# A change to a kernel

A Trainium2 kernel in raw Bass. Each change is traced through the code before it is run; then its result is given, and at the end why.

## The inputs

From the reference program:

~~~python
D_MODEL = 1024
BATCH = 1
SEQ = 1024
DEPTH = 2
DEC_BATCH = 1
DEC_SEQ = 64
PAST_LEN = 128
CHUNK = 64
PLE_DIM = 256
ALPHA = (2 * DEPTH) ** 0.25
BETA = (8 * DEPTH) ** -0.25
NORM_EPS = 1e-5
A_WIDTH = D_MODEL // 2
A_BLOCKS = 8
A_BLOCK_DIM = A_WIDTH // A_BLOCKS
A_CONV = 4
A_C = 8.0
B_HEADS = 4
B_HEAD_DIM = 128
B_WIDTH = B_HEADS * B_HEAD_DIM
B_CONV = 4
C_HEAD_DIM = 64
C_WIDTH = D_MODEL // 2
C_HEADS = C_WIDTH // C_HEAD_DIM
C_DECAY_LORA = 64
C_AAA_LORA = 64
C_GATE_LORA = 128
C_LNX_EPS = 64e-5
C_PROJ = 3 * C_WIDTH + C_DECAY_LORA + C_AAA_LORA + C_GATE_LORA
D_HEADS = 4
D_Q_LORA = 384
D_KV_LORA = 256
D_NOPE = 128
D_ROPE = 64
D_V = 128
D_WIDTH = D_HEADS * D_V
D_PROJ = D_Q_LORA + D_KV_LORA + D_ROPE
MLA_SCALE = (D_NOPE + D_ROPE) ** -0.5
ROPE_THETA = 10000.0
Q_BLOCK = 128
D_FF = 2816
FFN_CONV = 3
IN0 = 2 * A_WIDTH + 4 * B_WIDTH + 2 * B_HEADS
IN1 = C_PROJ + D_PROJ
kernel_name = 'hybrid_streaming_encoder_step'
~~~

The reference program's inputs, by name, type and shape:

~~~text
x_prompt: float32 [1, 1024, 1024]
x_sample: float32 [1, 64, 1024]
state_a_conv: float32 [1, 3, 512]
state_a_h: float32 [1, 512]
state_b_conv: float32 [1, 3, 1536]
state_b_s: float32 [1, 4, 128, 128]
state_c_shift: float32 [1, 1, 1792]
state_c_s: float32 [1, 8, 64, 64]
cache_d_ckv: float32 [1, 128, 256]
cache_d_krope: float32 [1, 128, 64]
state_ffn_conv: float32 [2, 1, 2, 5632]
p_prompt: float32 [2, 1, 1024, 256]
p_sample: float32 [2, 1, 64, 256]
w_in0: float32 [1024, 3080]
a_conv_w: float32 [4, 512]
a_conv_b: float32 [512]
a_w_r: float32 [8, 64, 64]
a_b_r: float32 [512]
a_w_i: float32 [8, 64, 64]
a_b_i: float32 [512]
a_lambda: float32 [512]
b_conv_w: float32 [4, 1536]
b_a_log: float32 [4]
b_dt_bias: float32 [4]
b_norm_g: float32 [128]
w_out0: float32 [1024, 1024]
w_in1: float32 [1024, 2496]
c_mu: float32 [1792]
c_w0: float32 [512]
c_w2: float32 [64, 512]
c_a0: float32 [512]
c_a2: float32 [64, 512]
c_g2: float32 [128, 512]
c_k_k: float32 [512]
c_k_a: float32 [512]
c_r_k: float32 [8, 64]
c_lnx_g: float32 [512]
c_lnx_b: float32 [512]
d_qa_g: float32 [384]
d_w_qb: float32 [384, 768]
d_kva_g: float32 [256]
d_w_kvb: float32 [256, 1024]
w_out1: float32 [1024, 1024]
ln_mix_g: float32 [2, 1024]
ln_mix_b: float32 [2, 1024]
ffn_w_up: float32 [2, 1024, 5632]
ffn_conv_w: float32 [2, 3, 5632]
ffn_conv_b: float32 [2, 5632]
ffn_w_down: float32 [2, 2816, 1024]
ln_ffn_g: float32 [2, 1024]
ln_ffn_b: float32 [2, 1024]
ple_w_gate: float32 [2, 1024, 1024]
ple_b_gate: float32 [2, 1024]
ple_w_proj: float32 [2, 256, 1024]
~~~

## The kernel

This version passes the check below. Parts that the changes do not touch are left out, as marked.

~~~python
def _np():
    import numpy as np
    return np
def column_plan():
    names = [("a_conv_w0", 4), ("a_conv_w1", 4), ("a_conv_w2", 4), ("a_conv_w3", 4)]
    plan, at = {}, 0
    for name, n in [("conv0_w0", 16), ("conv0_w1", 16), ("conv0_w2", 16), ("conv0_w3", 16), ("conv0_b", 16),
                    ("a_b_r", 4), ("a_b_i", 4), ("a_lambda", 4), ("b_norm_g", 1), ("c_mu", 14), ("c_w0", 4), ("c_a0", 4),
                    ("c_k_k", 4), ("c_k_a", 4), ("c_r_k", 4), ("c_lnx_g", 4), ("c_lnx_b", 4), ("d_qa_g", 3), ("d_kva_g", 2)]:
        plan[name] = at
        at += n
    for layer in range(2):
# ... lines 13 to 18 left out
    plan, at = {}, 0
# ... lines 20 to 27 left out
    plan, at = {}, 0
# ... lines 29 to 33 left out
def lay_out(inp):
# ... lines 35 to 74 left out
    w1 = a["w_in1"]
# ... lines 76 to 113 left out
    sp, nsmall = small_plan()
# ... lines 115 to 178 left out
    for at in (3, 0):
        out.append(rows(conv[:, 0:4], at, 3))
    for at in (1, 0):
        out.append(rows(h, at, 1)[0])
    for at in (3, 0):
# ... lines 184 to 186 left out
    for at in (1, 0):
# ... lines 188 to 193 left out
    for at in (2, 0):
        out.append(np.stack([rows(f[:, i * 44:(i + 1) * 44], at, 2) for i in range(2)]))
    return tuple(out)
def build(nc, io, NU):
# ... lines 198 to 206 left out
    sp_, NSMALL = small_plan()
# ... lines 208 to 212 left out
    with ctx:
# ... lines 214 to 221 left out
        SMALL = sb("SMALL", [128, NSMALL])
# ... lines 223 to 231 left out
        PS = ctx.enter_context(nc.psum_tensor("PS", [128, 8, 512], F32))
        def at(name, shape, offset, dt=F32):
            assert offset % 32 == 0
            n = 4
            for x in shape[1:]:
                n *= x
            assert offset + n <= SLAB, (name, offset + n, SLAB)
            return nc.alloc_sbuf_tensor_at(name, shape, dt, offset=base + offset)
# ... lines 240 to 294 left out
        def room(name, shape, dt=F32):
            t, n = at(name, shape, place[0], dt), 4
            for x in shape[1:]:
                n *= x
            place[0] += -(-n // 32) * 32
            return t
        def both(name, *shape):
            return [room("%s%d" % (name, p), [128, *shape]) for p in range(2)]
        LORA = room("LORA", [128, 2, 512])
        WG = room("WG", [128, 2, NT])
        RKV, PREP, BG, NORM = both("RKV", 3, NT), both("PREP", 4, NT), both("BG", 2, NT), both("NORM", NT)
# ... lines 306 to 323 stand in the diff
        place[0] = behind_states
        BGL, SQC, INC = both("BGL", 2, NT), both("SQC", NT), both("INC", NT)
        def small(name, n, first=0):
            return SMALL[:, sp_[name] + first:sp_[name] + first + n]
        IDENT, ONES, UPPER = small("identity", 128), small("ones", 128), small("upper", 128)
# ... lines 329 to 385 left out
        e_pe, e_act, e_dve, f_mean, f_var, f_act, f_dve = [sem(x) for x in (
            "e_pe", "e_act", "e_dve", "f_mean", "f_var", "f_act", "f_dve")]
        f_in = [sem("f_in0"), sem("f_in1")]
        c_ready, lora_in, c_state_in, c_state_set, c_state_out = [sem(x) for x in (
            "c_ready", "lora_in", "c_state_in", "c_state_set", "c_state_out")]
        c_in, c_pe, c_act, c_dve, c_pool = [[sem("%s%d" % (x, p)) for p in range(2)] for x in (
# ... lines 392 to 402 left out
            def at(self, i, name):
                return i * self.count + self.index[name] + 1
# ... lines 405 to 411 left out
        def level_mask(l):
            return small("level", 128, 128 * l)
        G_ACT = Stages("staged", "exps", "ko", "vb", *["w%d" % l for l in range(1, 7)], "v_new", "out")
        def heads_of(x):
            if x.shape[1] == 4:
                return x.unsqueeze(2).to_broadcast([128, 4, 128])
            return x.unsqueeze(1).to_broadcast([128, 4, 128])
        def per_head(bank):
            return PS[:, bank, :].rearrange("p (h n) -> p h n", h=4)
# ... lines 421 to 433 left out
                self.n, self.i = self.start + self.per * count, None
        def banks(slot, width=BW):
            return PS[:, 4 * slot:4 * slot + 4, 0:width]
# ... lines 437 to 444 stand in the diff
                self.count = len(names)
# ... lines 446 to 458 stand in the diff
        F_ACT = Stages("square", "ln", "inv", "affine", "hi")
        F_DVE = Stages("centred", "scaled", "plus", "gated", "lo")
        C_POOL = ChunkStages("a", "b", "v")
        C_SAMPLE = (0, 8)
        def is_sample(j):
            return isinstance(j[0], int) and j == C_SAMPLE
        def starts_set(j):
            return isinstance(j[0], int) and j == (0, 0)
        def is_first(j, p):
            return isinstance(j[0], int) and j == (0, 0) and p == 0
        def other(j, p):
            return (j[0], j[1] - 1) if p == 0 else j
        def chunk_columns(j, p):
            if is_sample(j):
# ... lines 473 to 492 left out
        def stacked(p, n, half):
            return PS[:, 4 * p + n, 256 * half:256 * half + 256].rearrange("p (m n) -> p m n", m=4)
        def pairs_of(x, n=64):
            return x.unsqueeze(1).to_broadcast([x.shape[0], 4, n])
        def half(h):
            return slice(64 * h, 64 * h + 64)
        PAIR_ID, PAIR_ONES = small("pair_identity", 64), small("pair_ones", 128)
# ... lines 500 to 528 left out
        def _(sp):
            sp.dma_start(COL[:, :], io["columns"]).then_inc(params_in, 16)
            sp.dma_start(SMALL[:, :], io["small"]).then_inc(params_in, 16)
            for k in range(8):
                sp.dma_start(X32[:, k, :], io["x"][:, k, :]).then_inc(x_in, 16)
            for s in range(2):
                sp.dma_start(RAW[:, s, :], io["units"][s]).then_inc(raw_in[s], 16)
            def load_units(first, last):
                with sp.Fori(first, last) as i:
                    for s in range(2):
                        sp.wait_ge(unit_split, 2 * i + s - 1)
                        sp.dma_start(RAW[:, s, :], io["units"][ds(2 * i + s, 1), :, :].rearrange("a p n -> p (a n)"))\
                          .then_inc(raw_in[s], 16)
            load_units(1, OUT_UNIT[1] // 2 + 2)
            sp.wait_ge(a_hi, 73)
            sp.dma_start(WG[:, :, :], CROW[12:14, :, :].rearrange("k p n -> p k n")).then_inc(e_wg, 16)
            sp.dma_start(LORA[:, :, :], io["w_lora"]).then_inc(lora_in, 16)
            def load_rows(m):
                sp.dma_start(RKV[m % 2][:, :, :], CROW[0:12, :, :].rearrange("(k m) p n -> m p k n", m=4)[m])\
# ... lines 548 to 550 left out
            for m in range(4):
                sp.wait_ge(e_dve, E_DVE.at(m, "bonus") - 1)
                sp.wait_ge(e_act, E_ACT.at(m, "g") - 1)
                sp.dma_start(PROW.rearrange("(k m) p n -> m p k n", m=4)[m], PREP[m % 2][:, :, :]).then_inc(e_out[m % 2], 16)
                sp.dma_start(BROW.rearrange("(k m) p n -> m p k n", m=4)[m], BG[m % 2][:, :, :]).then_inc(e_out[m % 2], 16)
                if m < 2:
                    load_rows(m + 2)
            for p in range(2):
                sp.wait_ge(e_out[p], 64)
            def load_tokens(p, columns):
                for first, rows_of in ((0, CROW[0:4]), (4, CROW[8:12]), (8, PROW)):
# ... lines 562 to 568 stand in the diff
                for p in range(2):
                    sp.wait_ge(c_pool[p], C_POOL.at((i, 0), "v"))
                    sp.wait_ge(c_dve[p], C_DVE.at((i, 0), "rs"))
                    load_tokens(p, chunk_columns((i, 1), p))
# ... lines 573 to 579 stand in the diff
                sp.dma_start(BGL[m % 2][:, :, :], BROW.rearrange("(k m) p n -> m p k n", m=4)[m]).then_inc(f_in[m % 2], 16)
            load_units(OUT_UNIT[1] // 2 + 2, NU // 2)
            sp.wait_ge(kept_ready, 1)
            sp.dma_start(io["kept"], KEPT[:, :]).then_inc(outs_done, 16)
            sp.wait_ge(outs_done, 16)
        @block.gpsimd
        def _(pool):
            ZERO = EPS[:, 3:4]
            def zeros(h):
                return EPS[half(h), 3:4].unsqueeze(2).to_broadcast([64, 4, 64])
            pool.wait_ge(eps_set, 4)
            def split_units(first, last):
                with pool.Fori(first, last) as i:
                    for s in range(2):
                        pool.wait_ge(raw_in[s], 16 * i + 16)
                        pool.wait_ge(unit_done, 2 * i + s + 1)
                        nc.gpsimd.tensor_tensor(WHI[:, s, :], RAW[:, s, :], ZERO.to_broadcast([128, 1024]), ALU.add)\
                            .then_inc(hi_split, 1)
                        pool.wait_ge(hi_split, 2 * i + s + 1)
                        nc.gpsimd.tensor_tensor(WLO[:, s, :], RAW[:, s, :], WHI[:, s, :], ALU.subtract)\
                          .then_inc(unit_split, 1)
            split_units(0, OUT_UNIT[1] // 2 + 1)
            def c_step(name, j, p):
                if name != "prep1":
                    return
                pool.wait_ge(c_dve[p], C_DVE.at(j, "as"))
                for h in range(2):
                    last = nc.gpsimd.tensor_tensor(A_B[p][half(h), :, half(h)], ARI[p][half(h), :, 0:64], zeros(h), ALU.add)
                last.then_inc(c_pool[p], 1)
                pool.wait_ge(c_dve[p], C_DVE.at(j, "bs"))
                for h in range(2):
                    last = nc.gpsimd.tensor_tensor(B_B[p][half(h), :, half(h)], B_S[p][half(h), :, :], zeros(h), ALU.add)
                last.then_inc(c_pool[p], 1)
                for h in range(2):
                    last = nc.gpsimd.tensor_tensor(V_B[p][half(h), :, half(h)], CIN[p][half(h), 4:8, :], zeros(h), ALU.add)
                last.then_inc(c_pool[p], 1)
            pool.wait_ge(c_ready, 1)
# ... lines 617 to 619 left out
        def _(pe):
# ... lines 621 to 662 left out
            def by_head(bank, lhs, rhs, start=True, stop=True):
                for h in range(4):
                    last = nc.tensor.matmul(PS[:, bank, 128 * h:128 * h + 128], lhs[:, h, :], rhs[:, h, :],
                                            start=start, stop=stop)
                return last
# ... lines 668 to 671 left out
            def prepare(i, p):
# ... lines 673 to 677 left out
                by_head(b + 1, KT[p], KT[p]).then_inc(s, 1)
                by_head(b + 2, KT[p], QT[p]).then_inc(s, 1)
# ... lines 680 to 682 left out
                pe.wait_ge(gdn_dve[p], G_DVE.at(i, "m0"))
                turned(b + 1, LM[p]).then_inc(s, 1)
            def level(l, i, p):
                s, b = gdn_pe[p], 4 * p
                pe.wait_ge(gdn_dve[p], G_DVE.at(i, "m%d" % l))
                by_head(b + 1, LM[p], TT[p]).then_inc(s, 1)
                pe.wait_ge(gdn_act[p], G_ACT.at(i, "w%d" % l))
                by_head(b + 2, TA[p], WW[p]).then_inc(s, 1)
                if l < 6:
                    by_head(b + 3, WW[p], TA[p]).then_inc(s, 1)
            def carry(i, p, before, state):
# ... lines 694 to 696 left out
                by_head(b, KT[p], state).then_inc(s, 1)
                pe.wait_ge(gdn_dve[p], G_DVE.at(i, "r"))
                by_head(b + 1, TT[p], RR[p]).then_inc(s, 1)
# ... lines 700 to 705 left out
                by_head(b + 3, KO[p], VN[p]).then_inc(s, 1)
# ... lines 707 to 881 left out
            def back(i, hh, n):
# ... lines 883 to 886 left out
                nc.tensor.transpose(PS[:, 7, 0:nq], OB[0:nq, g, :], IDENT[0:nq, 0:nq]).then_inc(a_back, 1)
# ... lines 888 to 899 left out
            def c_blocks(out, lhs, rhs, more=()):
                terms = [(lhs, rhs)] + list(more)
                for m in range(4):
                    for n, (l, r) in enumerate(terms):
                        last = nc.tensor.matmul(out[:, m, :], l[:, m, :], r if len(r.shape) == 2 else r[:, m, :],
                                                start=n == 0, stop=n == len(terms) - 1)
                return last
            def c_step(name, j, p):
# ... lines 908 to 922 stand in the diff
                    last.then_inc(s, 1)
# ... lines 924 to 964 stand in the diff
                                            start=True, stop=True)
                return last
            whole = slice(0, 128)
# ... lines 968 to 970 left out
            for m in range(4):
                if m:
                    pe.wait_ge(e_act, E_ACT.at(m - 1, "ln") - 1)
                e_product(m, 0, LORA[0:64, 0, 128 * m:128 * m + 128], WG[:, 0, :], half(0)).then_inc(e_pe, 1)
                if m:
                    pe.wait_ge(e_dve, E_DVE.at(m - 1, "bonus") - 1)
                e_product(m, 1, LORA[64:128, 0, 128 * m:128 * m + 128], WG[:, 0, :], half(1)).then_inc(e_pe, 1)
                pe.wait_ge(e_act, E_ACT.at(m, "w") - 1)
                e_product(m, 2, LORA[:, 1, 128 * m:128 * m + 128], WG[:, 1, :], whole).then_inc(e_pe, 1)
                pe.wait_ge(e_act, E_ACT.at(m, "square") - 1)
                e_product(m, 3, PAIR_ONES, NORM[m % 2], whole).then_inc(e_pe, 1)
                pe.wait_ge(e_dve, E_DVE.at(m, "rkk") - 1)
# ... lines 983 to 989 stand in the diff
                        pe.wait_ge(f_dve, F_DVE.at(m - 1, "centred") - 1)
                    for n in range(NB):
# ... lines 992 to 1003 left out
        def _(act):
# ... lines 1005 to 1050 left out
            act.dma_start(RGW[:, :, :, :], io["w_gates"]).then_inc(gates_in, 16)
# ... lines 1052 to 1094 left out
            act.dma_start(SS[:, :, :], io["s_b"]).then_inc(state_in, 16)
# ... lines 1096 to 1119 left out
            def level(l, i, p):
                act.wait_ge(gdn_pe[p], G_PE.at(i, "w%d" % l))
                nc.scalar.activation(WW[p][:, :, :], per_head(4 * p + 1), ACT.Copy).then_inc(gdn_act[p], 1)
            def carry(i, p, n=128):
# ... lines 1124 to 1126 left out
                nc.scalar.activation(VN[p][:, :, :], per_head(b + 1), ACT.Copy).then_inc(s, 1)
                act.wait_ge(gdn_pe[p], G_PE.at(i, "o"))
                nc.scalar.activation(OT[:, :, ds(t0, n)], per_head(b + 2)[:, :, 0:n], ACT.Copy).then_inc(s, 1)
# ... lines 1130 to 1142 left out
            act.dma_start(io["s_b_p"], SP[:, :, :]).then_inc(state_out, 16)
            act.wait_ge(gdn_dve[0], G_DVE.before(5))
            act.dma_start(io["s_b_s"], SS[:, :, :]).then_inc(state_out, 16)
# ... lines 1146 to 1148 left out
            act.dma_start(XR[:, :, :], io["x"]).then_inc(x_back, 16)
# ... lines 1150 to 1202 left out
            def layer_end(l):
# ... lines 1204 to 1211 left out
                act.dma_start(P32[:, :, :], io["p"][l]).then_inc(p_in, 16)
# ... lines 1213 to 1257 left out
            act.dma_start(ROPE[:, :, :], io["rope"]).then_inc(mla_in, 16)
            act.dma_start(CCK[:, :, :], io["cache_ckv"]).then_inc(cache_in, 16)
            act.dma_start(KRR[:, NT:NK], io["cache_krope"]).then_inc(kr_cache_in, 16)
# ... lines 1261 to 1276 left out
            act.dma_start(io["ckv"], CR[:, :, :]).then_inc(c_out, 16)
            act.wait_ge(kr_done, 1)
            act.dma_start(io["krope"], KRR[0:64, 0:NT]).then_inc(kr_out, 16)
# ... lines 1280 to 1339 left out
            def c_step(name, j, p):
                s = c_act[p]
                level = int(name[1:]) if name[0] in "wt" else 0
                if name == "prep0":
                    act.wait_ge(c_dve[p], C_DVE.at(j, "scan"))
                    nc.scalar.activation(PX[p][:, :, 1:65], CIN[p][:, 12:16, :], ACT.Exp, scale=-DECAY).then_inc(s, 1)
                    nc.scalar.activation(PI_S[p][:, :, :], CIN[p][:, 12:16, :], ACT.Exp, scale=DECAY).then_inc(s, 1)
                elif name == "prep2":
                    act.wait_ge(c_pe[p], C_PE.at(j, "bg"))
                    act.wait_ge(c_dve[p], C_DVE.at(j, "rb"))
                    for h in range(2):
                        last = nc.scalar.activation(BT_B[p][half(h), :, half(h)], per_head(4 * p + 3)[half(h), :, 64:128],
                                                    ACT.Copy, scale=-1.0)
                    last.then_inc(s, 1)
                    act.wait_ge(c_dve[p], C_DVE.at(j, "rk"))
                    for h in range(2):
                        last = nc.scalar.activation(
                            KT_B[p][half(h), :, half(h)].rearrange("p (b m) n -> p b m n", b=2),
                            k_group(p)[half(h), :, :].rearrange("p b (m n) -> p b m n", m=2)[:, :, :, 128:192], ACT.Copy)
# ... lines 1359 to 1395 stand in the diff
            nc.scalar.activation(WG[:, 1, :], WG[:, 1, :], ACT.Sigmoid).then_inc(wg_ready, 1)
            for m in range(4):
                p = m % 2
# ... lines 1399 to 1414 left out
            act.wait_ge(c_ready, 1)
# ... lines 1416 to 1426 left out
            for m in range(4):
                act.wait_ge(f_dve, F_DVE.at(m, "centred") - 1)
                nc.scalar.activation(SQC[m % 2][:, :], CO[:, m, :], ACT.Square).then_inc(f_act, 1)
# ... lines 1430 to 1437 stand in the diff
            act.wait_ge(gate_added, 20)
            act.dma_start(io["y"], Y[:, :, :]).then_inc(y_out, 16)
            act.wait_ge(y_out, 16)
            act.wait_ge(kr_out, 16)
        @block.vector
        def _(dve):
# ... lines 1444 to 1447 left out
            for k in range(8):
                dve.wait_ge(xh_ready, k + 1)
                nc.vector.tensor_tensor(XL[:, k, :], X32[:, k, :], XH[:, k, :], ALU.subtract).then_inc(xl_ready, 1)
            dve.wait_ge(params_in, 32)
            step(nc.vector.tensor_copy(WBAH[:, :], small("w_beta_alpha", 64)))
            nc.vector.tensor_tensor(WBAL[:, :], small("w_beta_alpha", 64), WBAH[:, :], ALU.subtract).then_inc(ba_split, 1)
            with dve.Fori(0, 8) as i:
                step.enter(i, 10)
                for s in range(2):
                    dve.wait_ge(slot_act, 2 * i + s + 7)
                    step(nc.vector.tensor_copy(U0[:, s, S0 - 3:S0],
                                               SMALL[:, ds(sp_["hist_conv0"] + 6 * i + 3 * s, 3)]))
# ... lines 1460 to 1466 left out
                    nc.vector.scalar_tensor_tensor(y, U0[:, s, 1:NT - 3], col_at("conv0_w0", 2 * i + s), y,
                                                   ALU.mult, ALU.add).then_inc(conv_done, 1)
# ... lines 1469 to 1487 left out
            for m in range(4):
# ... lines 1489 to 1508 left out
                nc.vector.tensor_tensor(XL[:, m, 4:NT], MIX[0][:, 4:NT], XH[:, m, 4:NT], ALU.subtract).then_inc(rg_vec, 1)
# ... lines 1510 to 1518 left out
            def prepare(i, p):
# ... lines 1520 to 1522 left out
                nc.vector.tensor_tensor(LM[p][:, :, :], heads_of(UPPER), heads_of(GB[:, ds(g0, 4)]), ALU.mult).then_inc(s, 1)
# ... lines 1524 to 1531 left out
                nc.vector.tensor_tensor(DB[p][:, :, :], per_head(b + 1), DB[p][:, :, :], ALU.mult).then_inc(s, 1)
                step(nc.vector.tensor_tensor(DA[p][:, :, :], DA[p][:, :, :], heads_of(UPPER), ALU.mult))
                dve.wait_ge(gdn_pe[p], G_PE.at(i, "qk"))
                nc.vector.tensor_tensor(DA[p][:, :, :], per_head(b + 2), DA[p][:, :, :], ALU.mult).then_inc(s, 1)
                nc.vector.tensor_tensor(QT[p][:, :, :], QT[p][:, :, :], EG[p][:, :, :], ALU.mult).then_inc(s, 1)
                dve.wait_ge(s, G_DVE.at(i, "lower"))
                nc.vector.tensor_tensor(LM[p][:, :, :], DB[p][:, :, :], heads_of(level_mask(0)), ALU.mult).then_inc(s, 1)
                dve.wait_ge(s, G_DVE.at(i, "m0"))
                nc.vector.tensor_tensor(TA[p][:, :, :], heads_of(IDENT), LM[p][:, :, :], ALU.subtract)
                dve.wait_ge(gdn_pe[p], G_PE.at(i, "m_turned"))
                nc.vector.tensor_tensor(TT[p][:, :, :], heads_of(IDENT), per_head(b + 1), ALU.subtract).then_inc(s, 1)
                dve.wait_ge(s, G_DVE.at(i, "t0"))
                nc.vector.tensor_tensor(LM[p][:, :, :], DB[p][:, :, :], heads_of(level_mask(1)), ALU.mult).then_inc(s, 1)
            def level(l, i, p):
                s, b = gdn_dve[p], 4 * p
                dve.wait_ge(gdn_pe[p], G_PE.at(i, "tt%d" % l))
                nc.vector.tensor_tensor(TT[p][:, :, :], TT[p][:, :, :], per_head(b + 2), ALU.subtract).then_inc(s, 1)
                if l < 6:
                    dve.wait_ge(gdn_pe[p], G_PE.at(i, "ta%d" % l))
                    nc.vector.tensor_tensor(TA[p][:, :, :], TA[p][:, :, :], per_head(b + 3), ALU.subtract).then_inc(s, 1)
                    nc.vector.tensor_tensor(LM[p][:, :, :], DB[p][:, :, :], heads_of(level_mask(l + 1)), ALU.mult)\
                      .then_inc(s, 1)
            def carry(i, p, state):
# ... lines 1555 to 1559 left out
                nc.vector.tensor_tensor(RR[p][:, :, :], RR[p][:, :, :], VB[p][:, :, :], ALU.add).then_inc(s, 1)
# ... lines 1561 to 1564 left out
                nc.vector.tensor_tensor(state[:, :, :], state[:, :, :], per_head(b + 3), ALU.add).then_inc(s, 1)
# ... lines 1566 to 1588 left out
            def o_lo(h):
                dve.wait_ge(xh_ready, 12 + h + 1)
                nc.vector.tensor_tensor(XL[:, 4 + h, :], OT[:, h, :], XH[:, 4 + h, :], ALU.subtract).then_inc(mix_ready[0], 1)
# ... lines 1592 to 1601 left out
            def norm(n):
                dve.wait_ge(ln_mean, 1 + n)
                for k in range(8):
                    nc.vector.scalar_tensor_tensor(rows(Y[:, k, :]), banks(0), -1 / 1024, rows(Y[:, k, :]),
                                                   ALU.mult, ALU.add).then_inc(ln_sub, 1)
# ... lines 1607 to 1658 left out
            def layer_end(l):
# ... lines 1660 to 1666 left out
                with dve.Fori(0, 4) as i:
                    for s in range(2):
                        dve.wait_ge(unit_done, 2 * i + s + first + 3)
                        nc.vector.scalar_tensor_tensor(
                            rows(Y[:, ds(2 * i + s, 1), :].rearrange("p a n -> p (a n)")),
                            rows(XR[:, ds(2 * i + s, 1), :].rearrange("p a n -> p (a n)")), ALPHA, banks(s),
                            ALU.mult, ALU.add).then_inc(out_read, 1)
# ... lines 1674 to 1692 left out
                for j in range(2):
                    nc.vector.tensor_tensor(PL[:, j, :], P32[:, j, :], PH[:, j, :], ALU.subtract).then_inc(p_split, 1)
                norm(2 * l + 1)
                with dve.Fori(0, 4) as i:
                    step.enter(i, 2)
                    for s in range(2):
# ... lines 1699 to 1704 left out
                        nc.vector.tensor_tensor(y, y, SG[s][:, :], ALU.add).then_inc(gate_added, 1)
                step.leave(4)
            layer_end(0)
            for k in range(8):
                dve.wait_ge(x_hi, k + 1)
                nc.vector.tensor_tensor(XL[:, k, :], Y[:, k, :], XH[:, k, :], ALU.subtract).then_inc(x_lo, 1)
            gaps(x_lo, 8, in_ready)
            dve.wait_ge(x_out, 16)
            with dve.Fori(0, 7) as i:
                step.enter(i, 10)
                for s in range(2):
# ... lines 1716 to 1722 left out
                    nc.vector.scalar_tensor_tensor(DX[:, s, 4:NT], DX[:, s, 4:NT], col_at("c_mu", 2 * i + s), U1[:, s, 4:NT],
                                                   ALU.mult, ALU.add).then_inc(shifted, 1)
# ... lines 1725 to 1733 left out
            nc.vector.tensor_tensor(CL[:, :, NT:NK], CCK[:, :, :], CH[:, :, NT:NK], ALU.subtract).then_inc(m_lo, 1)
            for j in range(5):
# ... lines 1736 to 1738 left out
                nc.vector.tensor_tensor(l, x, h, ALU.subtract).then_inc(m_lo, 1)
            def rotate(out, x, slot, tmp, done):
                step(nc.vector.tensor_tensor(rows(tmp), banks(slot), rows(ROPE[:, 1, :]), ALU.mult))
                step(nc.vector.tensor_tensor(out, x, ROPE[:, 0, :], ALU.mult))
                nc.vector.tensor_tensor(out, out, tmp, ALU.add).then_inc(done, 1)
# ... lines 1744 to 1774 left out
            def low_out(i, hh, n):
# ... lines 1776 to 1779 left out
                nc.vector.tensor_tensor(XL[:, m, t0:t0 + own].rearrange("p a n -> p (a n)"), PS[:, 7, 0:own],
                                        XH[:, m, t0:t0 + own].rearrange("p a n -> p (a n)"), ALU.subtract).then_inc(a_hi, 1)
            order = [(hh, n) for hh in range(2) for n in range(STEPS)]
            with dve.Fori(0, 2) as i:
                step.enter(i, 2 * 9 * 2)
                top(i, 0, 0)
                for x, (hh, n) in enumerate(order):
                    if x + 1 < len(order):
                        top(i, *order[x + 1])
                    keys2(i, hh, n)
# ... lines 1790 to 1800 stand in the diff
                r, k, kk, kka = [CIN[p][:, n:n + 4, :] for n in (0, 8, 16, 20)]
                if name == "prep0":
                    dve.wait_ge(c_in[p], 48 * j[0] + 48 + 48 * j[1])
                    decay = CIN[p][:, 12:16, :].rearrange("p m n -> p (m n)")
                    nc.vector.tensor_tensor_scan(decay, RUN[:, :], decay, 0.0, ALU.mult, ALU.add).then_inc(s, 1)
                elif name == "prep1":
                    dve.wait_ge(c_act[p], C_ACT.at(j, "pi"))
                    nc.vector.tensor_tensor(ARI[p][:, :, 0:64], kk, PX[p][:, :, 0:64], ALU.mult).then_inc(s, 1)
                    nc.vector.tensor_tensor(B_S[p][:, :, :], kka, PI_S[p][:, :, :], ALU.mult).then_inc(s, 1)
                    for h in range(2):
                        last = nc.vector.tensor_tensor(K_B[p][half(h), :, half(h)], k[half(h), :, :],
                                                       PI_S[p][half(h), :, :], ALU.mult)
                    last.then_inc(s, 1)
                    nc.vector.tensor_tensor(ARI[p][:, :, 64:128], r, PX[p][:, :, 1:65], ALU.mult).then_inc(s, 1)
                elif name == "prep2":
                    dve.wait_ge(c_pe[p], C_PE.at(j, "l"))
                    level_blocks(0, p).then_inc(s, 1)
                    dve.wait_ge(s, C_DVE.at(j, "lm0"))
                    nc.vector.tensor_tensor(TA_B[p][:, :, :], heads_of(IDENT), LM_B[p][:, :, :], ALU.subtract).then_inc(s, 1)
                    dve.wait_ge(c_pe[p], C_PE.at(j, "bg"))
                    upper = small("pair_upper", 64)
                    nc.vector.scalar_tensor_tensor(RB_S[p][:, :, :], per_head(4 * p + 3)[:, :, 0:64], -1.0, pairs_of(upper),
                                                   ALU.mult, ALU.mult).then_inc(s, 1)
                    for h in range(2):
                        strict = small("pair_strict", 64)[half(h), :].unsqueeze(1).unsqueeze(1).to_broadcast([64, 2, 2, 64])
                        last = nc.vector.tensor_tensor(
                            AK_B[p][half(h), :, half(h)].rearrange("p (b m) n -> p b m n", b=2),
                            k_group(p)[half(h), :, :].rearrange("p b (m n) -> p b m n", m=2)[:, :, :, 0:64], strict, ALU.mult)
                    last.then_inc(s, 1)
                    nc.vector.tensor_tensor(
                        RK_S[p][:, :, :].rearrange("p (b m) n -> p b m n", b=2),
                        k_group(p).rearrange("p b (m n) -> p b m n", m=2)[:, :, :, 64:128],
# ... lines 1833 to 1867 stand in the diff
                p = m % 2
                r, k, v = [RKV[p][:, n, :] for n in range(3)]
                kk, k2, kka, x = PREP[p][:, KKR, :], PREP[p][:, K2R, :], PREP[p][:, KKAR, :], NORM[p][:, :]
# ... lines 1871 to 1875 left out
                nc.vector.scalar_tensor_tensor(k2, kka, -1.0, k, ALU.add, ALU.mult).then_inc(e_dve, 1)
                dve.wait_ge(e_dve, E_DVE.at(m, "k2a") - 1)
                nc.vector.scalar_tensor_tensor(k2, k2, col("c_k_a", m), k, ALU.mult, ALU.add).then_inc(e_dve, 1)
# ... lines 1879 to 1883 left out
                dve.wait_ge(e_pe, E_PE.at(m, "bonus") - 1)
                nc.vector.tensor_tensor(rows(BG[p][:, BONUSR, :]), banks((5 * m + 4) % 2), rows(v), ALU.mult).then_inc(e_dve, 1)
            for p in range(2):
# ... lines 1887 to 1893 stand in the diff
                nc.vector.memset(PX[p][:, :, 0:1], 1.0)
                nc.vector.tensor_copy(ARI[p][:, :, 128:192], pairs_of(PAIR_ID))
            nc.vector.memset(CO[:, :, 0:S0], 0.0)
            nc.vector.memset(CO[:, :, S0 + 64:P0], 0.0)
            nc.vector.engine_nop().then_inc(c_ready, 1)
            dve.wait_ge(c_ready, 1)
            run_chunks(dve, c_step)
            for m in range(4):
                o = CO[:, m, :]
                dve.wait_ge(f_mean, m + 1)
                nc.vector.scalar_tensor_tensor(rows(o), banks(0), -1 / 64, rows(o), ALU.mult, ALU.add).then_inc(f_dve, 1)
# ... lines 1905 to 1908 left out
                nc.vector.tensor_tensor(o, o, BGL[m % 2][:, BONUSR, :], ALU.add).then_inc(f_dve, 1)
# ... lines 1910 to 1912 left out
                nc.vector.tensor_tensor(XL[:, m, :], o, XH[:, m, :], ALU.subtract).then_inc(f_dve, 1)
# ... lines 1914 to 1917 left out
def kernel(**inputs):
# ... lines 1919 to 1923 left out
    arrays, io = {}, {}
    for name, v in lay_out(inputs).items():
        arrays["in_" + name] = v
        io[name] = nc.dram_tensor("in_" + name, v.shape, mybir.dt.float32, kind="ExternalInput").ap()
    for name, shape in outputs().items():
        io[name] = nc.dram_tensor("out_" + name, shape, mybir.dt.float32, kind="ExternalOutput").ap()
# ... lines 1930 to 1932 left out
~~~

## The check

Each version is built for the chip and then run in the instruction-level simulator with its race detector on. The run must end, and the outputs must be finite and agree with the reference within bounds. A version can fail by a data race, a semaphore race, a deadlock, NaN or inf, wrong values, a read of memory that it has not written, or a refusal by the build. The simulator fills memory that was never written with NaN and refuses most reads of bytes that still belong to an earlier tile.

## Change 1, to the kernel above

~~~diff
--- before.py
+++ after.py
@@ -306,18 +306,16 @@
         K2R, SIGR, KKR, KKAR, BONUSR, GR = 0, 1, 2, 3, 0, 1
         place[0] = AR
         RUN = room("RUN", [128, 256])
-        MS = [room("MS%d" % n, [128, 4, 64]) for n in range(2)]
-        MB = room("MB", [128, 4, 128])
+        MB = [room("MB%d" % n, [128, 4, 128]) for n in range(2)]
         behind_states = place[0]
         CIN = both("CIN", 24, 64)
-        A_B, B_B, K_B, V_B, LM_B, W_B, TA_B, AK_B, BT_B, KT_B, VT_B = [both(x, 4, 128) for x in (
-            "A_B", "B_B", "K_B", "V_B", "LM_B", "W_B", "TA_B", "AK_B", "BT_B", "KT_B", "VT_B")]
+        A_B, B_B, K_B, V_B, LM_B, W_B, TA_B, TT_B, AK_B, BT_B, KT_B, VT_B = [both(x, 4, 128) for x in (
+            "A_B", "B_B", "K_B", "V_B", "LM_B", "W_B", "TA_B", "TT_B", "AK_B", "BT_B", "KT_B", "VT_B")]
         ARI = both("ARI", 4, 192)
-        B_S, PI_S, TT_S, W_S, RB_S, RK_S, V_S = [both(x, 4, 64) for x in (
-            "B_S", "PI_S", "TT_S", "W_S", "RB_S", "RK_S", "V_S")]
+        B_S, PI_S, RB_S, RK_S = [both(x, 4, 64) for x in ("B_S", "PI_S", "RB_S", "RK_S")]
         PX = both("PX", 4, 65)
-        TT_B, U_B, X_S, U_S = V_B, K_B, W_S, B_S
-        ZEROED = [x[p] for x in (A_B, B_B, K_B, V_B, LM_B, W_B, AK_B, BT_B, KT_B, VT_B) for p in range(2)] + [MB]
+        U_B, X_B = K_B, W_B
+        ZEROED = [x[p] for x in (A_B, B_B, K_B, V_B, AK_B, BT_B, KT_B) for p in range(2)] + MB
         TAIL = SLAB // 32 * 32
         CO = at("CO", [128, 4, NT], TAIL - 4 * TILE)
         assert place[0] <= TAIL - 4 * TILE, (place[0], TAIL - 4 * TILE)
@@ -437,8 +435,8 @@
         def rows(x, width=BW):
             return x.rearrange("p (b n) -> p b n", n=width)
         C_LEVELS = range(1, 6)
-        FIRST = ["prep0", "prep1", "prep2", "prep3", "w1", "t1", "w2", "t2", "w3"]
-        SECOND = ["t3", "w4", "t4", "w5", "t5", "carry1", "carry2", "carry3", "carry4"]
+        FIRST = ["prep0", "prep1", "prep2", "prep3", "w1", "t1", "w2", "t2"]
+        SECOND = ["w3", "t3", "w4", "t4", "w5", "t5", "carry1", "carry2", "carry3"]
         class ChunkStages:
             def __init__(self, *names):
                 self.index = {n: k + 1 for k, n in enumerate(names)}
@@ -446,13 +444,12 @@
             def at(self, j, name):
                 return j[0] * self.count + (self.index[name] + self.count * j[1])
         C_PE = ChunkStages("l", "kg", "bg", "mt", "vt",
-                           *[x + str(l) for l in C_LEVELS for x in (("lw", "ta", "tt") if l < 5 else ("lw", "tt"))],
-                           "x", "u", "m", "o")
-        C_ACT = ChunkStages("px", "pi", "bt", "kt", "vs", "vt",
-                            *[x + str(l) for l in C_LEVELS for x in ("ws", "wb")[:2 - (l == 5)]], "x", "u", "o", "mb")
+                           *[x + str(l) for l in C_LEVELS for x in (("lw", "tt", "ta") if l < 5 else ("lw", "tt"))],
+                           "x", "u", "o", "m")
+        C_ACT = ChunkStages("px", "pi", "bt", "kt", "vt", *["w%d" % l for l in C_LEVELS], "x", "u", "o")
         C_DVE = ChunkStages("scan", "as", "bs", "kb", "rs", "lm0", "ta0", "rb", "ak", "rk", "tt0", "lm1",
-                            *[x for l in C_LEVELS for x in ["tt%d" % l] + (["ta%d" % l, "lm%d" % (l + 1)] if l < 5 else [])],
-                            "u", "m0", "m")
+                            *[x for l in C_LEVELS for x in (["lm%d" % (l + 1), "tt%d" % l, "ta%d" % l] if l < 5 else ["tt5"])],
+                            "m0", "m")
         E_PE = Stages("w", "a", "g", "norm", "bonus")
         E_ACT = Stages("w", "a", "g", "square", "ln", "inv")
         E_DVE = Stages("kk0", "k2a", "k2", "kk", "b", "rkk", "bonus")
@@ -562,7 +559,9 @@
                     n = rows_of.shape[0]
                     sp.dma_start(CIN[p][:, first:first + n, :], rows_of[:, :, columns].rearrange("a p n -> p a n"))\
                       .then_inc(c_in[p], 16)
-            sp.dma_start(MS[1][:, :, :], io["s_c"]).then_inc(c_state_in, 16)
+            sp.wait_ge(c_ready, 1)
+            for h in range(2):
+                sp.dma_start(MB[1][half(h), :, half(h)], io["s_c"][half(h)]).then_inc(c_state_in, 16)
             for p in range(2):
                 load_tokens(p, chunk_columns((0, 0), p))
             with sp.Fori(0, 7) as i:
@@ -573,7 +572,7 @@
             sp.wait_ge(c_pool[0], C_POOL.at((0, 7), "v"))
             sp.wait_ge(c_dve[0], C_DVE.at((0, 7), "rs"))
             load_tokens(0, chunk_columns(C_SAMPLE, 0))
-            sp.wait_ge(c_act[0], C_ACT.at(C_SAMPLE, "mb"))
+            sp.wait_ge(c_act[0], C_ACT.at(C_SAMPLE, "o"))
             for m in range(4):
                 if m >= 2:
                     sp.wait_ge(f_dve, F_DVE.at(m - 2, "gated") - 1)
@@ -908,15 +907,13 @@
                 b, s = 4 * p, c_pe[p]
                 level = int(name[1:]) if name[0] in "wt" else 0
                 if name == "prep2":
-                    pe.wait_ge(c_pool[p], C_POOL.at(j, "a"))
-                    pe.wait_ge(c_dve[p], C_DVE.at(j, "bs"))
-                    c_blocks(stacked(p, 0, 0), A_B[p], B_S[p]).then_inc(s, 1)
+                    pe.wait_ge(c_pool[p], C_POOL.at(j, "b"))
+                    c_blocks(per_head(b), A_B[p], B_B[p]).then_inc(s, 1)
                     pe.wait_ge(c_dve[p], C_DVE.at(j, "rs"))
                     for m in range(4):
                         last = nc.tensor.matmul(k_group(p)[:, m // 2, 192 * (m % 2):192 * (m % 2) + 192], K_B[p][:, m, :],
                                                 ARI[p][:, m, :], start=True, stop=True)
                     last.then_inc(s, 1)
-                    pe.wait_ge(c_pool[p], C_POOL.at(j, "b"))
                     for m in range(4):
                         last = nc.tensor.matmul(per_head(b + 3)[:, m, :], B_B[p][:, m, :], ARI[p][:, m, 64:192],
                                                 start=True, stop=True)
@@ -924,41 +921,35 @@
                 elif name == "prep3":
                     pe.wait_ge(c_act[p], C_ACT.at(j, "kt"))
                     pe.wait_ge(c_dve[p], C_DVE.at(j, "rk"))
-                    c_blocks(stacked(p, 1, 0), LM_B[p], PAIR_ID).then_inc(s, 1)
+                    c_blocks(per_head(b + 1), LM_B[p], IDENT).then_inc(s, 1)
                     pe.wait_ge(c_pool[p], C_POOL.at(j, "v"))
-                    c_blocks(stacked(p, 2, 0), V_B[p], PAIR_ID).then_inc(s, 1)
+                    c_blocks(per_head(b + 2), V_B[p], IDENT).then_inc(s, 1)
                 elif name[0] == "w":
-                    pe.wait_ge(c_dve[p], C_DVE.at(j, "lm%d" % level))
-                    c_blocks(stacked(p, 1, 0), LM_B[p], TT_S[p]).then_inc(s, 1)
+                    pe.wait_ge(c_dve[p], C_DVE.at(j, "tt%d" % (level - 1) if level > 1 else "lm1"))
+                    c_blocks(per_head(b + 1), LM_B[p], TT_B[p]).then_inc(s, 1)
                 elif name[0] == "t":
+                    if level == 1:
+                        pe.wait_ge(c_act[p], C_ACT.at(j, "vt"))
+                    pe.wait_ge(c_dve[p], C_DVE.at(j, "ta%d" % (level - 1)))
+                    pe.wait_ge(c_act[p], C_ACT.at(j, "w%d" % level))
+                    c_blocks(per_head(b + 2), TA_B[p], W_B[p]).then_inc(s, 1)
                     if level < 5:
-                        pe.wait_ge(c_act[p], C_ACT.at(j, "wb%d" % level))
-                        by_head(b + 3, W_B[p], TA_B[p]).then_inc(s, 1)
-                    else:
-                        pe.wait_ge(c_act[p], C_ACT.at(j, "ws5"))
-                    c_blocks(stacked(p, 2, 0), TA_B[p], W_S[p]).then_inc(s, 1)
+                        c_blocks(per_head(b + 3), W_B[p], TA_B[p]).then_inc(s, 1)
                 elif name == "carry1":
-                    state = MS[is_sample(j)]
                     if is_sample(j):
-                        pe.wait_ge(c_state_in, 16)
+                        pe.wait_ge(c_state_in, 32)
                     elif not is_first(j, p):
                         pe.wait_ge(c_dve[1 - p], C_DVE.at(other(j, p), "m"))
-                    pe.wait_ge(c_act[p], C_ACT.at(j, "vt"))
-                    c_blocks(stacked(p, 1, 0), A_B[p], state, [(AK_B[p], V_S[p])]).then_inc(s, 1)
+                    c_blocks(per_head(b + 1), A_B[p], MB[is_sample(j)], [(AK_B[p], VT_B[p])]).then_inc(s, 1)
                 elif name == "carry2":
                     pe.wait_ge(c_act[p], C_ACT.at(j, "x"))
                     pe.wait_ge(c_dve[p], C_DVE.at(j, "tt5"))
-                    c_blocks(stacked(p, 2, 0), TT_B[p], X_S[p]).then_inc(s, 1)
+                    c_blocks(per_head(b + 2), TT_B[p], X_B[p]).then_inc(s, 1)
                 elif name == "carry3":
                     pe.wait_ge(c_act[p], C_ACT.at(j, "u"))
-                    c_blocks(stacked(p, 3, 0), BT_B[p], U_S[p], [(KT_B[p], V_S[p])]).then_inc(s, 1)
-                    if is_sample(j):
-                        pe.wait_ge(c_state_set, 1)
-                    elif not is_first(j, p):
-                        pe.wait_ge(c_act[1 - p], C_ACT.at(other(j, p), "mb"))
-                    pe.wait_ge(c_dve[p], C_DVE.at(j, "u"))
-                    c_blocks(stacked(p, 1, 0), MB, ARI[p][:, :, 64:128], [(U_B[p], RB_S[p]), (VT_B[p], RK_S[p])])\
+                    c_blocks(stacked(p, 1, 0), MB[is_sample(j)], ARI[p][:, :, 64:128], [(U_B[p], RB_S[p]), (VT_B[p], RK_S[p])])\
                         .then_inc(s, 1)
+                    c_blocks(per_head(b + 3), BT_B[p], U_B[p], [(KT_B[p], VT_B[p])]).then_inc(s, 1)
             def e_product(m, use, lhs, rhs, partitions):
                 for n in range(NB):
                     last = nc.tensor.matmul(PS[:, 4 * ((5 * m + use) % 2) + n, 0:BW], lhs, rhs[partitions, n * BW:(n + 1) * BW],
@@ -983,7 +974,8 @@
                 e_product(m, 4, PAIR_ONES, NORM[m % 2], whole).then_inc(e_pe, 1)
             pe.wait_ge(e_dve, E_DVE.at(3, "bonus") - 1)
             run_chunks(pe, c_step)
-            pe.wait_ge(c_act[0], C_ACT.at(C_SAMPLE, "mb"))
+            pe.wait_ge(c_act[0], C_ACT.at(C_SAMPLE, "o"))
+            pe.wait_ge(c_dve[0], C_DVE.at(C_SAMPLE, "m"))
             for m in range(5):
                 if m < 4:
                     if m:
@@ -1359,37 +1351,19 @@
                     last.then_inc(s, 1)
                 elif name == "prep3":
                     act.wait_ge(c_pe[p], C_PE.at(j, "vt"))
-                    nc.scalar.activation(V_S[p][:, :, :], stacked(p, 2, 0), ACT.Copy).then_inc(s, 1)
-                    for h in range(2):
-                        last = nc.scalar.activation(VT_B[p][half(h), :, half(h)], stacked(p, 2, 0)[half(h), :, :], ACT.Copy)
-                    last.then_inc(s, 1)
+                    nc.scalar.activation(VT_B[p][:, :, :], per_head(4 * p + 2), ACT.Copy).then_inc(s, 1)
                 elif name[0] == "w":
                     act.wait_ge(c_pe[p], C_PE.at(j, "lw%d" % level))
-                    nc.scalar.activation(W_S[p][:, :, :], stacked(p, 1, 0), ACT.Copy).then_inc(s, 1)
-                    if level < 5:
-                        for h in range(2):
-                            last = nc.scalar.activation(W_B[p][half(h), :, half(h)], stacked(p, 1, 0)[half(h), :, :], ACT.Copy)
-                        last.then_inc(s, 1)
+                    nc.scalar.activation(W_B[p][:, :, :], per_head(4 * p + 1), ACT.Copy).then_inc(s, 1)
                 elif name == "carry1":
                     act.wait_ge(c_pe[p], C_PE.at(j, "x"))
-                    nc.scalar.activation(X_S[p][:, :, :], stacked(p, 1, 0), ACT.Copy).then_inc(s, 1)
+                    nc.scalar.activation(X_B[p][:, :, :], per_head(4 * p + 1), ACT.Copy).then_inc(s, 1)
                 elif name == "carry2":
                     act.wait_ge(c_pe[p], C_PE.at(j, "u"))
-                    nc.scalar.activation(U_S[p][:, :, :], stacked(p, 2, 0), ACT.Copy).then_inc(s, 1)
+                    nc.scalar.activation(U_B[p][:, :, :], per_head(4 * p + 2), ACT.Copy).then_inc(s, 1)
                 elif name == "carry3":
-                    if is_sample(j):
-                        act.wait_ge(c_state_in, 16)
-                        act.wait_ge(c_pe[1], C_PE.at((0, 7), "o"))
-                        for h in range(2):
-                            last = nc.scalar.activation(MB[half(h), :, half(h)], MS[1][half(h), :, :], ACT.Copy)
-                        last.then_inc(c_state_set, 1)
                     act.wait_ge(c_pe[p], C_PE.at(j, "o"))
                     nc.scalar.activation(CO[:, :, chunk_columns(j, p)], stacked(p, 1, 0), ACT.Copy).then_inc(s, 1)
-                elif name == "carry4":
-                    act.wait_ge(c_dve[p], C_DVE.at(j, "m"))
-                    for h in range(2):
-                        last = nc.scalar.activation(MB[half(h), :, half(h)], MS[is_sample(j)][half(h), :, :], ACT.Copy)
-                    last.then_inc(s, 1)
             act.wait_ge(a_hi, 73)
             act.wait_ge(e_wg, 16)
             nc.scalar.activation(WG[0:64, 0, :], WG[0:64, 0, :], ACT.Tanh).then_inc(wg_ready, 1)
@@ -1430,8 +1404,9 @@
                 f_ln(m)
             for n, (out, p, j) in enumerate((("s_c_p", 1, (0, 7)), ("s_c_s", 0, C_SAMPLE))):
                 act.wait_ge(c_dve[p], C_DVE.at(j, "m"))
-                act.dma_start(io[out], MS[n][:, :, :]).then_inc(c_state_out, 16)
-            act.wait_ge(c_state_out, 32)
+                for h in range(2):
+                    act.dma_start(io[out][half(h)], MB[n][half(h), :, half(h)]).then_inc(c_state_out, 16)
+            act.wait_ge(c_state_out, 64)
             act.wait_ge(f_dve, F_DVE.at(3, "lo") - 1)
             act.dma_start(XR[:, :, :], XROW).then_inc(x_back, 16)
             layer_end(1)
@@ -1790,11 +1765,7 @@
                     low_out(i, hh, n)
             step.leave(2)
             def level_blocks(l, p):
-                for h in range(2):
-                    mask = SMALL[half(h), sp_["level"] + 128 * l + 64 * h:sp_["level"] + 128 * l + 64 * h + 64]
-                    last = nc.vector.tensor_tensor(LM_B[p][half(h), :, half(h)], stacked(p, 0, 0)[half(h), :, :],
-                                                   pairs_of(mask), ALU.mult)
-                return last
+                return nc.vector.tensor_tensor(LM_B[p][:, :, :], per_head(4 * p), heads_of(level_mask(l)), ALU.mult)
             def c_step(name, j, p):
                 s = c_dve[p]
                 level = int(name[1:]) if name[0] in "wt" else 0
@@ -1833,35 +1804,26 @@
                         upper.unsqueeze(1).unsqueeze(1).to_broadcast([128, 2, 2, 64]), ALU.mult).then_inc(s, 1)
                 elif name == "prep3":
                     dve.wait_ge(c_pe[p], C_PE.at(j, "mt"))
-                    nc.vector.tensor_tensor(TT_S[p][:, :, :], pairs_of(PAIR_ID), stacked(p, 1, 0), ALU.subtract).then_inc(s, 1)
+                    nc.vector.tensor_tensor(TT_B[p][:, :, :], heads_of(IDENT), per_head(4 * p + 1), ALU.subtract).then_inc(s, 1)
                     dve.wait_ge(s, C_DVE.at(j, "ta0"))
                     level_blocks(1, p).then_inc(s, 1)
-                elif name == "t5":
-                    dve.wait_ge(c_pe[p], C_PE.at(j, "tt5"))
-                    for h in range(2):
-                        last = nc.vector.tensor_tensor(TT_B[p][half(h), :, half(h)], TT_S[p][half(h), :, :],
-                                                       stacked(p, 2, 0)[half(h), :, :], ALU.subtract)
-                    last.then_inc(s, 1)
+                elif name[0] == "w":
+                    if level < 5:
+                        dve.wait_ge(c_pe[p], C_PE.at(j, "lw%d" % level))
+                        level_blocks(level + 1, p).then_inc(s, 1)
                 elif name[0] == "t":
                     dve.wait_ge(c_pe[p], C_PE.at(j, "tt%d" % level))
-                    nc.vector.tensor_tensor(TT_S[p][:, :, :], TT_S[p][:, :, :], stacked(p, 2, 0), ALU.subtract).then_inc(s, 1)
-                    nc.vector.tensor_tensor(TA_B[p][:, :, :], TA_B[p][:, :, :], per_head(4 * p + 3), ALU.subtract).then_inc(s, 1)
-                    level_blocks(level + 1, p).then_inc(s, 1)
-                elif name == "carry2":
-                    dve.wait_ge(c_act[p], C_ACT.at(j, "u"))
-                    for h in range(2):
-                        last = nc.vector.tensor_copy(U_B[p][half(h), :, half(h)], U_S[p][half(h), :, :])
-                    last.then_inc(s, 1)
+                    nc.vector.tensor_tensor(TT_B[p][:, :, :], TT_B[p][:, :, :], per_head(4 * p + 2), ALU.subtract).then_inc(s, 1)
+                    if level < 5:
+                        dve.wait_ge(c_pe[p], C_PE.at(j, "ta%d" % level))
+                        nc.vector.tensor_tensor(TA_B[p][:, :, :], TA_B[p][:, :, :], per_head(4 * p + 3), ALU.subtract)\
+                            .then_inc(s, 1)
                 elif name == "carry3":
-                    state = MS[is_sample(j)]
-                    if is_sample(j):
-                        dve.wait_ge(c_state_set, 1)
+                    state = MB[is_sample(j)]
                     dve.wait_ge(c_pe[p], C_PE.at(j, "m"))
-                    if not is_first(j, p):
-                        dve.wait_ge(c_act[1 - p], C_ACT.at(other(j, p), "mb"))
-                    nc.vector.tensor_tensor(state[:, :, :], state[:, :, :], stacked(p, 3, 0), ALU.add).then_inc(s, 1)
+                    nc.vector.tensor_tensor(state[:, :, :], state[:, :, :], per_head(4 * p + 3), ALU.add).then_inc(s, 1)
                     dve.wait_ge(s, C_DVE.at(j, "m0"))
-                    nc.vector.tensor_tensor(state[:, :, :], state[:, :, :], PX[p][:, :, 64:65].to_broadcast([128, 4, 64]),
+                    nc.vector.tensor_tensor(state[:, :, :], state[:, :, :], PX[p][:, :, 64:65].to_broadcast([128, 4, 128]),
                                             ALU.mult).then_inc(s, 1)
             dve.wait_ge(a_hi, 73)
             for m in range(4):
@@ -1887,7 +1849,6 @@
                 dve.wait_ge(e_out[p], 64)
             for x in ZEROED:
                 nc.vector.memset(x[:, :, :], 0.0)
-            step(nc.vector.memset(MS[0][:, :, :], 0.0))
             step(nc.vector.memset(RUN[:, :], 1.0))
             nc.vector.memset(RUN[:, :].rearrange("p (c t) -> p c t", t=64)[:, :, 0:1], 0.0)
             for p in range(2):
~~~

### Trace

1. Hunks in order.
   - Allocation: `MS` goes, `MB` becomes two `[128, 4, 128]` states, `TT_B` gets its own room, `TT_S, W_S, V_S` go, `X_B` aliases `W_B`, and `ZEROED` loses `LM_B`, `W_B`, `VT_B`.
   - Stage lists: `FIRST` has 8 names and `SECOND` 9. `C_PE`, `C_ACT` and `C_DVE` are renumbered.
   - SP: it waits for `c_ready`, then two DMAs fill `MB[1]`. Its wait before the BGL loads is on ACT `"o"` instead of `"mb"`.
   - PE: products become full 128-column blocks in banks b to b+3, and `o` now precedes `m`.
   - PE tail: it waits for ACT `"o"` and DVE `"m"`.
   - ACT: single full copies, with no `mb` stage. The state output uses four DMAs and a wait for 64.
   - DVE: full masks, `lm` moved into the `w` stages, state updated in `MB`, one `step(memset)` removed.

2. Space. The state part was RUN 1024 + 2·1024 + 2048 = 5120 bytes, and is now 1024 + 2·2048 = 5120, so `behind_states` does not move. Behind it, one more pair of `[4,128]` adds 4096 and three fewer pairs of `[4,64]` take away 6144. The total shrinks by 2048, so the assert on `place[0]` still holds.

3. Do the stage numbers match the program order?
   - DVE: scan; as, bs, kb, rs; lm0, ta0, rb, ak, rk; tt0, lm1; then lm2 (w1), tt1, ta1 (t1), up to lm5, tt4, ta4. `w5` does nothing because of `if level < 5`. Then tt5, m0, m. This equals the list.
   - ACT: px, pi, bt, kt, vt, w1 to w5, x, u, o, which is 13 increments, and matches.
   - PE: l, kg, bg, mt, vt, then lw, tt, ta for each level (lw5, tt5 last), x, u, o, m. In `t` the code issues tt before ta, as listed.
   All three agree.

4. Does any reader see unwritten or nonzero off-diagonal bytes? `A_B`, `B_B`, `K_B`, `V_B`, `AK_B`, `BT_B`, `KT_B` are still zeroed and then written on diagonal blocks. `LM_B`, `TT_B`, `TA_B`, `W_B` and `VT_B` are written whole before their first read: lm0 precedes mt, tt0 precedes lw1, `w1` precedes tt1, vt precedes x. L = A_B^T B_B has zero off-diagonal blocks, so `level_mask(l)` over 128 columns yields the same diagonal as the removed per-half slices. `U_B` now overwrites all of `K_B`, but the off-diagonal values are products of zero blocks, so the next chunk's diagonal-only `kb` still finds zeros there.

5. Bank b. l fills all 512 columns. Could `k_group` or bg share it? The definition of `k_group` is left out. Its groups are 384 fp32 wide, which the earlier 256-column l could not have shared a bank with, and bg fills b+3, so it lies in b+1 and b+2. The last earlier reader of bank b is lm5 of the previous same-slot chunk. PE waits for pool `"b"`, the pool waits for DVE `"bs"`, and DVE is past lm5 by then. Closed.

6. Bank b+1. mt follows the waits for `"kt"` and `"rk"`, which end the `k_group` reads. lw1 waits for lm1, after tt0 read mt. lw2 waits for tt1 and follows PE's wait for `"w1"` in `t1`. x comes after the `"w5"` wait, and o after the `"u"` wait, which is later than x on ACT. The next kg waits for `"rs"`, which needs ACT `"pi"`, later on ACT than the previous o. Every reuse is gated.

7. Banks b+2 and b+3. tt1 overwrites vt after `"vt"`; tt2 waits for ta1, which counts after tt1; u waits for tt5. ta1 in b+3 follows the bt and rb reads through the mt waits. ta2 is behind the ta1 wait; m is behind ta4. The next bg follows DVE's m0 read through `"rs"`. No two engines meet in a bank here.

8. Operand reuse. `LM_B` is rewritten as lm2 only after `lw1`, and PE's lw2 waits for tt1, which is numbered after lm2. `TA_B` is rewritten only after PE's ta, which follows tt in order; the Trainium skill states in its tensor engine page that matmuls complete in program order. `X_B` overwrites `W_B` after x, hence after tt5. DVE's in-place reads of `TT_B` and `TA_B` are separated from their previous writes by PE waits on those writes, so the same-engine stale read that the Vector page warns about is avoided; m0 to m has its own wait.

9. State. First chunk: `MB[0]` is memset before `c_ready`, and PE reaches x only through the pool, which waited for it. Middle chunk: x waits for `C_DVE.at(other(j, p), "m")` of the other slot; o follows x on PE and reads the same old state. DVE changes it only after `"m"`, by which time o is complete. The separate `mb` copy and its waits are therefore not needed. Sample (0,8): x waits for `c_state_in` at 32, the full count of both DMAs, and DVE inherits that order through PE. The zeroing of `MB[1]` precedes its DMAs through `c_ready`.

10. Does SP's new `c_ready` wait close a cycle? DVE needs `e_out` at 64, which SP issues earlier, and then runs only memsets and copies to the increment. No cycle follows.

11. SP's early release: after sample `"o"`, PE's m may still read `BT_B`, `U_B`, `KT_B`, `VT_B` while BGL is loaded over the region from `behind_states`. Do they overlap? CIN takes 12288 bytes, `A_B` ends at 16384, `B_B` at 20480, where `U_B` begins. BGL takes 16·NT bytes, so it stays below 20480 for NT under 1280. NT's line is left out; 1024 + 64 tokens plus short gaps come to about 1100, about 17.6 KB. The bytes hit are CIN, `A_B` and part of `B_B`, whose last readers precede o. `SQC` does reach `U_B`, but ACT writes it only after `"centred"`, which follows DVE's m. PE's tail waits for both `"o"` and `"m"`.

12. Outputs: `MB[n][half(h), :, half(h)]` to `io[out][half(h)]`, four DMAs, 64 increments, after `"m"`. `MB[0]` is not touched by the sample chunk. DVE operands keep one PSUM input each; `PX` broadcast to 128 columns is on SBUF. The removed `step` around the `MS[0]` memset leaves `step(memset(RUN))` ordering the overlapping RUN write.

13. `run_chunks` is left out, and how it pairs 8 names with 9 cannot be read. Nothing printed demands equal lengths. Each engine uses the same lists, and all waits point to stages earlier in the common order.

14. No printed line leads to a fault. The riskiest new access is the BGL load under `"o"` instead of the later `"mb"`; it closes on `U_B` starting 20480 bytes in. The remaining doubt is the unseen pairing in `run_chunks`. The forecast is a pass.

Verdict before the run: it passes the check (chance of passing: 85 in 100).

### Result

The version passed the check.

## Why change 1 passed

A near version failed with a data race:

~~~text
PsumBankConflict: PSUM bank conflict (core 0): DVE READ(PS) and the earlier PE WRITE(PS) both use PSUM bank 3, partitions 0-31, and nothing orders them: the earlier instruction is PE instruction #16470 and engine DVE is only synchronized with PE instructions through #16466.
Prior Instruction I-5643 :  PE Matmult out=[dt.float32@PS_set+1536:[[4096, 128], [1, 274]]] in=[dt.float32@CO_192_set+822:[[4384, 128], [1, 274]], dt.float32@SMALL_set+256:[[2106, 128], [1, 128]]] start_tensor_calc=True stop_tensor_calc=True tile_size=(128, 128) tile_position=(0, 0)  update:S[f_mean]++1
[cut]
~~~

From that version to this one:

~~~diff
--- before.py
+++ after.py
@@ -976,4 +976,5 @@
             run_chunks(pe, c_step)
             pe.wait_ge(c_act[0], C_ACT.at(C_SAMPLE, "o"))
+            pe.wait_ge(c_dve[0], C_DVE.at(C_SAMPLE, "m"))
             for m in range(5):
                 if m < 4:
~~~

The easiest break is the hand-over from the chunks to the final normalisation. PE now issues `"o"` before the state product, whose result `c_blocks(per_head(b + 3), ...)` leaves in bank 3 for `p` = 0. DVE reads it in `nc.vector.tensor_tensor(state[:, :, :], state[:, :, :], per_head(4 * p + 3), ALU.add)`. ACT's `"o"` therefore orders nothing about that read.

The near version's PE tail waited only for `C_ACT.at(C_SAMPLE, "o")`. Its message names a PE matmul with `update:S[f_mean]++1` at offset 1536 = 3 · 512, bank 3, as the prior write, and a DVE read of that bank. DVE was synchronised only through #16466, while the write is #16470. The read is likely the sample chunk's state add, since the message does not print it.

`pe.wait_ge(c_dve[0], C_DVE.at(C_SAMPLE, "m"))` holds PE until both state updates are done. Before the change the tail waited for `"mb"`, and ACT reached that only after `act.wait_ge(c_dve[p], C_DVE.at(j, "m"))`; deleting `carry4` removed that link.

The deciding rule, from the message and the PSUM page of the Trainium skill, is that a PE write and a DVE read of one bank and quadrant must be ordered.

On a chip. No chip run of this version is shown, and a pass in the simulator leaves that open.

The trace in hindsight. The forecast was right. Step 11 decided it only in part: it quoted that "PE's tail waits for both `"o"` and `"m"`", but used it for SBUF reuse under BGL and SQC. Bank 3, where the near version failed, was never followed past the chunks; step 7 followed it only to the next chunk's bg, behind DVE's m0 read, and step 14 named the BGL load as riskiest. 

Step 5 inferred the place of `k_group` from bank widths, step 11 guessed NT, and step 13 left `run_chunks` open. The message's row of 4384 elements for `CO` gives NT = 1096, so BGL takes 17536 bytes, below 20480. The pass settles the pairing of 8 and 9 names for the simulator.

To carry over. When a change deletes a stage or swaps the order of two products, list what each later wait on that stage also implied, and follow every PSUM bank's last reader into the next phase that writes the bank.
